# A change to a kernel

A Trainium2 kernel in Tile. Each change is traced through the code before it is run; then its result is given, and at the end why.

## The inputs

From the reference program:

~~~python
D_MODEL = 2048
BATCH = 1
SEQ = 256
DEPTH = 2
EPS = 1e-6
N_EVEN = (DEPTH + 1) // 2
N_ODD = DEPTH // 2
D_CONV = D_MODEL // 2
D_POOL = D_MODEL - D_CONV
CONV_WIDTH = 31
POOL_WINDOWS = (2, 4, 8, 16)
POOL_GROUPS = len(POOL_WINDOWS)
POOL_GROUP_DIM = D_POOL // POOL_GROUPS
D_IN = 2 * D_CONV + D_POOL
FOURIER_GROUPS = 8
FOURIER_GROUP_DIM = D_MODEL // FOURIER_GROUPS
D_FF = 4 * D_MODEL
PLE_DIM = 256
kernel_name = "hybrid_conv_pool_fourier_encoder"
_drawn_inputs = setup_inputs
def setup_inputs(seed: int = 0) -> dict:
    key = jax.random.key(seed)
    ks = iter(jax.random.split(key, 32))
    def w(shape, fan_in):
        return jax.random.normal(next(ks), shape, jnp.float32) * (fan_in ** -0.5)
    def gain(shape):
        return 1.0 + 0.1 * jax.random.normal(next(ks), shape, jnp.float32)
    def small(shape):
        return 0.02 * jax.random.normal(next(ks), shape, jnp.float32)
    return {
        "x": jax.random.normal(next(ks), (BATCH, SEQ, D_MODEL), jnp.float32),
        "p": jax.random.normal(next(ks), (DEPTH, BATCH, SEQ, PLE_DIM), jnp.float32),
        "ev_norm": gain((N_EVEN, D_MODEL)),
        "ev_w_in": w((N_EVEN, D_MODEL, D_IN), D_MODEL),
        "ev_conv_w": w((N_EVEN, CONV_WIDTH, D_CONV), CONV_WIDTH),
        "ev_conv_b": small((N_EVEN, D_CONV)),
        "ev_ln_g": gain((N_EVEN, D_CONV)),
        "ev_ln_b": small((N_EVEN, D_CONV)),
        "ev_pool_w": w((N_EVEN, POOL_GROUPS, POOL_GROUP_DIM, POOL_GROUP_DIM), POOL_GROUP_DIM),
        "ev_pool_scale": gain((N_EVEN, D_POOL)),
        "ev_w_out": w((N_EVEN, D_CONV + D_POOL, D_MODEL), D_CONV + D_POOL),
        "od_norm": gain((N_ODD, D_MODEL)),
        "od_w_out": w((N_ODD, D_MODEL, D_MODEL), D_MODEL),
        "mlp_norm": gain((DEPTH, D_MODEL)),
        "mlp_w1": w((DEPTH, D_MODEL, D_FF), D_MODEL),
        "mlp_w2": w((DEPTH, D_FF, D_MODEL), D_FF),
        "ple_norm": gain((DEPTH, D_MODEL)),
        "ple_w_gate": w((DEPTH, D_MODEL, D_MODEL), D_MODEL),
        "ple_w_proj": w((DEPTH, PLE_DIM, D_MODEL), PLE_DIM),
        "final_norm": gain((D_MODEL,)),
    }
def setup_inputs(seed=0):
    import zlib
    import numpy as np
    out = dict(_drawn_inputs(seed))
    spreads = {}
    factors = {'ev_conv_b': 4.056, 'ev_ln_b': 7.707, 'ple_norm': 3.903}
    for name, (base, spread) in spreads.items():
        noise = np.random.default_rng([zlib.crc32(name.encode()), seed]).standard_normal(out[name].shape)
        drawn = base * np.exp(spread * noise) if base else spread * noise
        out[name] = __import__('jax').numpy.asarray(drawn.astype(out[name].dtype))
    for name, factor in factors.items():
        out[name] = (out[name] * factor).astype(out[name].dtype)
    return out
~~~

## The kernel

This version passes the check below. Parts that the changes do not touch are left out, as marked.

~~~python
import math
from contextlib import ExitStack
import numpy as np
import concourse.bass as bass
import concourse.tile as tile
from concourse import mybir
from concourse.masks import make_identity
from concourse._compat import with_exitstack
F32 = mybir.dt.float32
F32R = mybir.dt.float32r
I32 = mybir.dt.int32
AF = mybir.ActivationFunctionType
ALU = mybir.AluOpType
AX = mybir.AxisListType
P = 128
D = 2048
S = 256
DC = 1024
FF = 8192
TAPS = 31
HALF = 15
EPS = 1e-6
LAYERS = 2
PAD = S + 2 * HALF
SE = S + 2
# ... lines 26 to 31 stand in the diff
PASSES_W_STAYS = ((0, 0), (0, 1), (1, 0))
class Weights:
    def __init__(self, nc, raw_pool, hl_pool, split_ahead, load_ahead):
        self.nc, self.raw_pool, self.hl_pool = nc, raw_pool, hl_pool
        self.split_ahead, self.load_ahead = split_ahead, load_ahead
        self.srcs, self.todo, self.raw, self.ready, self.last = [], [], {}, {}, {}
        self.loaded = self.split = self.used = 0
        self.hold = 10 ** 6
        self.raws = RAW_BUFS - 1
# ... lines 41 to 66 stand in the diff
        w = cols // pieces
        for i in range(pieces):
            self.nc.sync.dma_start(out=t[:, i * w:(i + 1) * w], in_=src[:, i * w:(i + 1) * w])
            if i == 0 and after_first:
                after_first()
        self.raw[self.loaded] = t
# ... lines 73 to 92 stand in the diff
            del self.raw[r]
# ... lines 94 to 100 stand in the diff
        more = True
        while more:
            more = False
            if self.loaded < to_load and len(self.raw) < self.raws:
                self.load()
                more = True
            if self.split < to_split and self.loaded >= self.sources_of(self.split):
                self.divide()
                more = True
    def next(self):
        self.run_ahead()
        self.used += 1
        return self.ready.pop(self.used - 1)
@with_exitstack
def encoder(ctx: ExitStack, tc: tile.TileContext, a, out: bass.AP):
    nc = tc.nc
    const = ctx.enter_context(tc.tile_pool(name="const", bufs=1))
    raw_pool = ctx.enter_context(tc.tile_pool(name="raw_pool", bufs=RAW_BUFS))
    hl_pool = ctx.enter_context(tc.tile_pool(name="hl_pool", bufs=4))
    act_pool = ctx.enter_context(tc.tile_pool(name="act_pool", bufs=10))
    work = ctx.enter_context(tc.tile_pool(name="work", bufs=2))
    small = ctx.enter_context(tc.tile_pool(name="small", bufs=2))
    mm_pool = ctx.enter_context(tc.tile_pool(name="mm_pool", bufs=3, space=bass.MemoryType.PSUM))
    sm_pool = ctx.enter_context(tc.tile_pool(name="sm_pool", bufs=2, space=bass.MemoryType.PSUM))
    ws = Weights(nc, raw_pool, hl_pool, 3, 2)
    def add_in(j):
        for c in range(4):
            ws.add(a["w_in"][j, c], pieces=4 if j == 0 else 1, lo="vector" if j < 1 or j == 1 and c < 2 else "gpsimd")
    def add_out(n, cs, lo):
        for c in cs:
            ws.add(a["ev_w_out"][n, c], lo=lo)
    for j in (0, 1, 2, 4, 3):
        add_in(j)
    ws.add(a["pool_mean"][0], cols=1024, lo="gpsimd")
    add_in(5)
    ws.add(a["pool_w"][0], cols=1024, lo="gpsimd")
    ws.add(a["pool_mean"][1], cols=1024, lo="gpsimd")
    add_out(0, (2,), "gpsimd")
    ws.add(a["pool_w"][1], cols=1024, lo="gpsimd")
    add_out(2, (2, 3), "gpsimd")
    add_out(0, (3,), "gpsimd")
    add_out(1, (2, 3), "gpsimd")
    add_out(3, (2, 3), "vector")
    for n, c in ((0, 0), (1, 0), (0, 1), (1, 1), (2, 0), (2, 1), (3, 0), (3, 1)):
        add_out(n, (c,), "vector")
# ... lines 146 to 175 stand in the diff
    for n in range(4):
        for c in range(4):
            ws.add(a["od_w_out"][n, c])
    add_mlp(1)
    add_ple(1)
    x = const.tile([P, 2, D], F32, name="x")
    vT = const.tile([P, P + 8 * TAPS], F32, name="vT")
    cwT = vT[:, P:].rearrange("p (c k) -> p c k", c=8)
    warm = small.tile([P, 1], F32, name="warm", tag="warm", bufs=1)
    nc.gpsimd.memset(warm, 0.0)
    nc.scalar.activation(warm, warm, AF.Sigmoid)
    nc.sync.dma_start(out=vT, in_=a["vecs"])
    x_in = [act_pool.tile([P, 4, S], F32, tag="act", name=f"x_in{c}") for c in range(4)]
    def load_x(c, k):
        nc.sync.dma_start(out=x_in[c][:, k], in_=a["xT"][c, :, k])
    load_x(0, slice(0, 2))
    ws.load(lambda: load_x(0, slice(2, 4)))
    for c in range(1, 4):
        load_x(c, slice(0, 4))
        if c < 3:
            ws.load()
    ident = const.tile([P, P], F32, name="ident")
# ... lines 198 to 204 stand in the diff
        return tc.manual_schedule(engines={mybir.EngineType.Activation, mybir.EngineType.DVE})
    def put_off(f, steps=4):
        later.append([steps, f])
    def tick():
        for entry in later[:]:
            entry[0] -= 1
            if entry[0] <= 0:
                later.remove(entry)
                entry[1]()
    def act_tile(name):
        return act_pool.tile([P, 2, 4, S], F32R, tag="act", name=name)
    def divide_psum(dst, src, scale):
        hi, lo = dst
        nc.scalar.activation(hi, src, AF.Identity if scale is not None else AF.Copy,
                             scale=1.0 if scale is None else scale)
        if scale is None:
            nc.vector.tensor_tensor(lo, src, hi.bitcast(F32), ALU.subtract)
        else:
            nc.vector.scalar_tensor_tensor(lo, src, scale, hi.bitcast(F32), ALU.mult, ALU.subtract)
    def rsqrt(y, v, scale, shape, pool, tags):
        m = pool.tile(shape, F32, name="rs_m", tag=tags[0])
        nc.vector.tensor_scalar(m, v, scale, EPS, ALU.mult, ALU.add)
        nc.vector.tensor_single_scalar(y.bitcast(I32), m.bitcast(I32), 1, ALU.logical_shift_right)
        nc.vector.tensor_scalar(y.bitcast(I32), y.bitcast(I32), -1.0, RSQRT_MAGIC, ALU.mult, ALU.add)
        for _ in range(3):
            q = pool.tile(shape, F32, name="rs_q", tag=tags[1])
            nc.vector.scalar_tensor_tensor(q, y, -0.5, y, ALU.mult, ALU.mult)
            nc.vector.tensor_tensor(q, q, m, ALU.mult)
            nc.vector.scalar_tensor_tensor(y, q, 1.5, y, ALU.add, ALU.mult)
    class Norm:
        def __init__(self, name, row, parts=4):
            self.name, self.row = name, row
            self.ssq = small.tile([P, 2, parts], F32, name=f"ssq_{name}", tag="ssq")
            if parts > 4:
                nc.vector.memset(self.ssq, 0.0)
            self.rstd = small.tile([P, 2], F32, name=f"rstd_{name}", tag="rstd")
            self.xT = [None] * 4
        def squares(self, c, ts=(0, 1), cols=slice(0, 512), at=None):
            at = c if at is None else at
            for t in ts:
                junk = work.tile([P, 512], mybir.dt.bfloat16, name="junk", tag="junk", bufs=1)
                nc.scalar.activation(junk[:, cols], x[:, t, c * 512 + cols.start:c * 512 + cols.stop], AF.Square,
                                     accum_out=self.ssq[:, t, at:at + 1])
        def finish(self, ts=slice(0, 2)):
            n = ts.stop - ts.start
            tot = small.tile([P, n], F32, name=f"tot_{self.name}", tag="tot")
            nc.vector.tensor_reduce(tot, self.ssq[:, ts], AX.X, ALU.add)
            rsqrt(self.rstd[:, ts], tot, 1.0 / D, [P, n], small, ("rm", "rq"))
        def scale(self, c, src, hs=(0, 1)):
            if hs[0] == 0:
                self.xT[c] = act_tile(f"xT_{self.name}_{c}")
            xt = self.xT[c]
            for h in hs:
                s = src(h)
# ... lines 259 to 265 stand in the diff
                    k = 4 * c + 2 * h + j
# ... lines 267 to 276 stand in the diff
        return [ps[:, :512], ps[:, 512:]]
    def rows_product(ps, acts, kts, first, last, w=None, ts=(0, 1), cols=slice(0, 512)):
# ... lines 279 to 293 stand in the diff
        for w, act in pairs:
            for sw, sa in PASSES_W_STAYS:
                nc.tensor.matmul(out_ps, lhsT=w[sw], rhs=act[sa], start=bank_first and i == 0,
                                 stop=i == n - 1, skip_group_check=True)
                i += 1
    def add_to_x(ps, n, scale=None):
        for t in range(2):
            xs = x[:, t, n * 512:(n + 1) * 512]
            if scale is None:
                nc.vector.tensor_tensor(xs, ps[:, t * 512:(t + 1) * 512], xs, ALU.add)
            else:
                nc.vector.scalar_tensor_tensor(xs, ps[:, t * 512:(t + 1) * 512], scale[:, t:t + 1], xs,
                                               ALU.mult, ALU.add)
    def halves(tile_, *idx):
        return tuple(tile_[(slice(None), h) + idx] for h in range(2))
    norm = Norm("ev", R_EV)
    with in_order():
        for c in range(4):
            def x_part(h):
                return x_in[c][:, 2 * h:2 * h + 2]
            if c == 0:
                norm.scale(c, x_part, (0,))
                ws.divide(lambda: norm.scale(c, x_part, (1,)))
            else:
                norm.scale(c, x_part)
                if c == 3:
                    ws.load()
                ws.divide()
            nc.scalar.activation(x_in[c], x_in[c], AF.Square)
            if c:
                nc.vector.tensor_tensor(x_in[0], x_in[0], x_in[c], ALU.add)
    cv = act_pool.tile([P, 8, S], F32, tag="act", name="cv")
    csum = work.tile([P, 2, S], F32, name="csum", tag="once", bufs=1)
    def first_rstd():
        tot = sm_pool.tile([P, 2], F32, tag="sm", name="tot_ev")
# ... lines 329 to 332 left out
        with tc.high_priority(offset=PRIO):
            rsqrt(norm.rstd, tot, DC / D, [P, 2], small, ("rm", "rq"))
    def conv_in(j):
        ps = psum_mm(f"ps_in{j}")
# ... lines 337 to 345 left out
        with tc.high_priority(offset=PRIO):
# ... lines 347 to 352 left out
    def conv(j, v):
# ... lines 354 to 357 left out
        vp = work.tile([P, 2, PAD], F32, name="vp", tag="vp")
# ... lines 359 to 361 left out
        accs = [sm_pool.tile([P, 512], F32, tag="sm", name=f"acc{j}{e}")[:, :S] for e in range(2)]
        for k in range(TAPS):
            for e, acc in enumerate(accs):
                ch = 2 * j + e
                src = vp[:, e, k:k + S]
# ... lines 367 to 376 left out
        ps = psum_mm(f"ps_pool{j}")
# ... lines 378 to 380 left out
        with tc.high_priority(offset=PRIO):
# ... lines 382 to 386 left out
        ps = psum_mm(f"ps_mean{j}").rearrange("p (e s) -> p e s", e=4)
# ... lines 388 to 392 left out
        with tc.high_priority(offset=PRIO):
# ... lines 394 to 398 left out
        ps = psum_mm(f"ps_pw{j}").rearrange("p (e s) -> p e s", e=4)
# ... lines 400 to 404 left out
        with tc.high_priority(offset=PRIO):
# ... lines 406 to 410 left out
        mean = sm_pool.tile([P, S], F32, tag="sm", name="ln_mean")
# ... lines 412 to 414 left out
        with tc.high_priority(offset=PRIO):
# ... lines 416 to 422 left out
    def layer_norm_swish(sq):
        var = sm_pool.tile([P, S], F32, tag="sm", name="ln_var")
        for e in range(2):
            nc.tensor.matmul(var, lhsT=ones, rhs=sq[:, e], start=e == 0, stop=e == 1)
        with tc.high_priority(offset=PRIO):
            rs = small.tile([P, S], F32, name="ln_rs", tag="ln_rs", bufs=1)
            rsqrt(rs, var, 1.0, [P, S], work, ("sr", "sv"))
            for j in range(2):
                y = act_tile(f"y_conv{j}")
                for e in range(4):
# ... lines 433 to 435 left out
                    sg = work.tile([P, S], F32, name="sg", tag="sr")
                    nc.scalar.activation(sg, cv[:, ch], AF.Sigmoid, scale=g, bias=b)
                    nc.vector.tensor_scalar(cv[:, ch], cv[:, ch], g, b, ALU.mult, ALU.add)
                    nc.vector.tensor_tensor(sg, sg, cv[:, ch], ALU.mult)
                    nc.scalar.activation(y[:, 0, e], sg, AF.Copy)
                    nc.vector.tensor_tensor(y[:, 1, e], sg, y[:, 0, e].bitcast(F32), ALU.subtract)
                ys[j] = y
    def pool_out(n):
        ps = psum_mm(f"ps_outp{n}")
        for c in (2, 3):
            rows_product(ps, ys[c], range(4), c == 2, c == 3)
        add_to_x(ps, n)
# ... lines 448 to 452 left out
    us.append(pool_in(1))
    ys = [None, None, pool_map(0, ms[0])]
    ms.append(pool_mix(1, us[1]))
    pss = [psum_mm("ps_out0")]
    rows_product(pss[0], ys[2], range(4), True, False)
    ys.append(pool_map(1, ms[1]))
    pool_out(2)
    rows_product(pss[0], ys[3], range(4), False, False)
    sq = layer_norm_mean()
    put_off(lambda: layer_norm_swish(sq), 4)
    pss.append(psum_mm("ps_out1"))
    for c in (2, 3):
        rows_product(pss[1], ys[c], range(4), c == 2, False)
    pool_out(3)
    norm = Norm("mlp0", R_MLP)
    for n in range(2):
        rows_product(pss[n], ys[0], range(4), False, False)
    for n in range(4):
        ps = pss[n] if n < 2 else psum_mm(f"ps_out{n}")
        for c in (1,) if n < 2 else (0, 1):
            rows_product(ps, ys[c], range(4), n > 1 and c == 0, c == 1)
        add_to_x(ps, n)
# ... lines 475 to 484 stand in the diff
        def w1(q):
            pss = [psum_mm(f"ps_h{i}_{q}{p}").rearrange("p (e s n) -> p e s n", e=2, s=2) for p in range(2)]
            for c in range(4):
                w = ws.next()
                blocks = [(p, e, kt, slice(kt * 512 + (2 * p + e) * P, kt * 512 + (2 * p + e + 1) * P))
                          for p in range(2) for e in range(2) for kt in range(4)]
                for p, e, kt, ch in blocks:
                    nc.tensor.matmul(pss[p][:, e], lhsT=w[:, 0, ch], rhs=norm.xT[c][:, :, kt],
                                     start=c == 0 and kt == 0, stop=False, skip_group_check=True)
                    if kt == 3 and e == 1:
                        tick()
                for p, e, kt, ch in blocks:
                    nc.tensor.matmul(pss[p][:, e, 1], lhsT=w[:, 1, ch], rhs=norm.xT[c][:, 0, kt],
# ... lines 498 to 552 stand in the diff
                for p in SEVEN[q % 2]:
                    if k % 2 == 0:
                        w = ws.next()
                    for kt in range(2):
                        for m, (s, j) in enumerate(PASSES_W_MOVES):
                            act = {1: h[:, s, kt, :P], 2: h[:, s, 2 + kt, :P], 4: h[:, s, 2 + kt, P:], 5: g[:, s, 0, kt],
                                   6: g[:, s, 1, kt], 7: g[:, s, 2, kt], 3: g[:, s, 3, kt]}[p]
                            col = (k % 2) * 1024 + kt * 512
                            nc.tensor.matmul(psum(p), lhsT=act, rhs=w[:, j, col:col + 512],
                                             start=q % 2 == 0 and kt == 0 and m == 0,
# ... lines 563 to 664 stand in the diff
    nc.gpsimd.memset(top.bitcast(F32), 0.0)
    for c in range(4):
        if c < 3:
            both = psum_mm(f"ps_z{c}").rearrange("p (g t d) -> p g t d", g=2, t=2)
            ps = [both[:, g] for g in range(2)]
        else:
            ps = [sm_pool.tile([P, 2, 256], F32, tag="sm", name=f"ps_z{c}{g}") for g in range(2)]
        for g in range(2):
            for k in range(2):
                for t in range(2):
                    for i, (s, m) in enumerate(PASSES_W_MOVES):
                        nc.tensor.matmul(ps[g][:, t], lhsT=norm.xT[c][:, s, 2 * g + k, t * P:(t + 1) * P],
# ... lines 677 to 679 left out
            tick()
            tick()
        z = act_pool.tile([P, 2, 2, 2, 256], F32R, tag="act", name=f"z{c}")
        for t in range(2):
            if c < 3:
                divide_psum(halves(z, slice(None), t), both[:, :, t], norm.rstd[:, t:t + 1])
            else:
                for g in range(2):
                    divide_psum(halves(z, g, t), ps[g][:, t], norm.rstd[:, t:t + 1])
# ... lines 689 to 691 left out
        zs.append(z)
    def mix(c):
        ps = psum_mm(f"ps_f{c}").rearrange("p (g s) -> p g s", g=2)
        for g in range(2):
            cols_product(ps[:, g, :SE], [
                (halves(zs[c], g, t, slice(odd * P, (odd + 1) * P)),
                 halves(dft, slice(512 + (2 * odd + t) * SE, 512 + (2 * odd + t + 1) * SE)))
                for odd in range(2) for t in range(2)], True)
        f = act_tile(f"f{c}")
        for rev, s in enumerate((slice(0, S), slice(S, 0, -1))):
            divide_psum(halves(f, slice(rev, 4, 2)), ps[:, :, s], None)
        fs.append(f)
    mix(0)
    mix(1)
    ps = sm_pool.tile([P, 512], F32, tag="sm", name="ps_top")[:, :SE]
    cols_product(ps, [(halves(top, t), halves(dft, slice(512 + t * SE, 512 + (t + 1) * SE))) for t in range(2)], True)
    tops = work.tile([8, 2, S], F32R, name="tops", tag="vp")
    divide_psum((tops[:, 0], tops[:, 1]), ps[:8, :S], None)
    ws.hold = len(ws.todo)
    ws.run_ahead()
    mix(2)
    mix(3)
    order.close()
    for g in range(8):
        nc.gpsimd.dma_start(out=fs[g // 2][0:1, :, 2 * (g % 2) + 1].bitcast(F32), in_=tops[g:g + 1].bitcast(F32))
    norm = Norm("mlp1", R_MLP + 16)
    for n in range(4):
        ps = psum_mm(f"ps_od{n}")
        for c in range(4):
            rows_product(ps, fs[c], range(4), c == 0, c == 3)
# ... lines 722 to 728 stand in the diff
    ov = out.rearrange("(t p) d -> p t d", p=P)
    def last(n, t, upto):
        if t is None:
            fin.squares(n)
            cols = slice(n * 512, (n + 1) * 512)
            for t in range(2):
                nc.vector.tensor_tensor(x[:, t, cols], x[:, t, cols], gfin[:, cols], ALU.mult)
            return
        with tc.high_priority(offset=PRIO):
            if t == 0:
                fin.squares(n, (t,))
            else:
                fin.squares(n, (t,), slice(upto - 256, upto), n + upto // 512)
            if upto < 512:
                return
            fin.finish(slice(t, t + 1))
            r = fin.rstd[:, t:t + 1]
            c = [x[:, t, i * 512:(i + 1) * 512] for i in range(4)]
            nc.vector.tensor_scalar(c[0], c[0], r, None, ALU.mult)
            nc.scalar.activation(c[1], c[1], AF.Copy, scale=r)
            nc.sync.dma_start(out=ov[:, t, :1024], in_=x[:, t, :1024])
# ... lines 750 to 756 stand in the diff
    return np.ascontiguousarray(w).reshape(nn // n, kk // k, P, k // P * n)
def _pool_mean():
    m = np.zeros((S, 4, S), np.float64)
    t = np.arange(S)
    for g, win in enumerate((2, 4, 8, 16)):
        lo = np.clip(t - win // 2, 0, S - 1)
        hi = np.clip(t + win // 2 - 1, 0, S - 1) + 1
        for s in range(S):
            m[lo[s]:hi[s], g, s] = 1.0 / (hi[s] - lo[s])
# ... lines 766 to 768 left out
def _dft():
# ... lines 770 to 774 left out
    parts = [m.reshape(2, P, -1).transpose(1, 0, 2).reshape(P, -1) / 16.0 for m in (ch, np.cos(ang * e), np.sin(ang * e))]
    return np.ascontiguousarray(np.concatenate(parts, axis=1)).astype(np.float32)
def _fourier_rows(w):
    order = np.concatenate([np.arange(129), 256 - np.arange(1, 128)])
    return w.reshape(8, 256, D)[:, order].reshape(D, D)
def kernel(**inputs):
# ... lines 781 to 787 left out
    proj = [i["ple_w_proj"][l].reshape(2, P, 4, 512).transpose(2, 1, 0, 3).reshape(4, P, 1024) for l in range(LAYERS)]
# ... lines 789 to 791 left out
    arrays = {
        "x": i["x"][0],
        "xT": i["x"][0].T.reshape(4, 4, P, S).transpose(0, 2, 1, 3),
# ... lines 795 to 803 left out
        "mlp_w1": np.stack([_tiles(i["mlp_w1"][l]) for l in range(LAYERS)]),
        "mlp_w2": np.stack([_tiles(i["mlp_w2"][l]) for l in range(LAYERS)]),
        "ple_w_gate": np.stack([_tiles(i["ple_w_gate"][l]) for l in range(LAYERS)]),
# ... lines 807 to 819 left out
~~~

## The check

Each version is built for the chip and then run in the instruction-level simulator with its race detector on. The run must end, and the outputs must be finite and agree with the reference within bounds. A version can fail by a data race, a semaphore race, a deadlock, NaN or inf, wrong values, a read of memory that it has not written, or a refusal by the build. The simulator fills memory that was never written with NaN and refuses most reads of bytes that still belong to an earlier tile. Tile gives a tile its slot at its first write; tiles of one tag take their slots in the order in which the code first writes them, while other ready work may be reordered; a deadlock over slots is found when the kernel is built.

## Change 1, to the kernel above

~~~diff
--- before.py
+++ after.py
@@ -26,6 +26,7 @@
 PRIO = 400
 RAW_BUFS = 4
 SEVEN = (1, 2, 5, 3, 6, 7, 4), (1, 5, 2, 6, 3, 7, 4)
+LATE_FIRST = 2, 3, 0, 1
 RSQRT_MAGIC = float(0x5F3759DF)
 R_EV, R_MLP, R_PLE, R_OD, R_CB, R_LG, R_LB, R_PS = 0, 16, 48, 80, 96, 104, 112, 120
 PASSES_W_MOVES = ((0, 0), (0, 1), (1, 0))
@@ -41,26 +42,31 @@
     def source(self, src, cols=2048, pieces=1):
         self.srcs.append((src, cols, pieces))
         return len(self.srcs) - 1
-    def made(self, steps, lo="vector"):
+    def made(self, steps):
         for step in steps:
             for r in (step[1][0], step[2][0]) if step[0] == "add" else (step[1][0],):
                 self.last[r] = len(self.todo)
-        self.todo.append((steps, lo))
+        self.todo.append(steps)
     def add(self, src, cols=2048, pieces=1, lo="vector"):
         r, w = self.source(src, cols, pieces), cols // pieces
-        self.made([("split", (r, i * w), i * w, w) for i in range(pieces)], lo)
-    def add_seven(self, tiles):
-        q, parts = 1024, []
+        self.made([("split", (r, i * w), i * w, w, lo) for i in range(pieces)])
+    def add_seven(self, tiles, aside):
+        q, parts, made_of = 1024, [], []
         for k, (x, y) in enumerate(tiles):
             x, y = self.source(x), self.source(y)
             made = {1: ((x, 0), []), 2: ((x, q), []), 3: ((y, q), []), 5: ((x, 0), [((x, 0), (y, 0))]),
                     6: ((x, 0), [((y, 0), (y, q)), ((x, 0), (y, q))]), 7: ((y, 0), []), 4: ((x, 0), [((x, 0), (x, q))])}
-            parts += [(p, *made[p]) for p in SEVEN[k]]
+            parts += [("gpsimd" if p in aside[k] else "vector", *made[p]) for p in SEVEN[k]]
         for k in range(0, len(parts), 2):
             two = list(enumerate(parts[k:k + 2]))
             adds = [("add", to, by, q) for _, (_, _, sums) in two for to, by in sums]
             two.sort(key=lambda part: (len(part[1][2]) > 0, part[0]))
-            self.made(adds + [("split", src, i * q, q) for i, (_, src, _) in two])
+            made_of.append(adds + [("split", src, i * q, q, lo) for i, (lo, src, _) in two])
+        for steps, later in zip(made_of, made_of[1:]):
+            if steps[0][0] == later[0][0] == "add" and later[0][1] != steps[-1][1]:
+                steps.insert(-1, later.pop(0))
+        for steps in made_of:
+            self.made(steps)
     def load(self, after_first=None):
         src, cols, pieces = self.srcs[self.loaded]
         t = self.raw_pool.tile([P, 2048], F32, tag="raw", name=f"raw{self.loaded}")
@@ -73,20 +79,16 @@
         self.loaded += 1
     def divide(self, after_first=None):
         n = self.split
-        steps, lo = self.todo[n]
+        steps = self.todo[n]
         hl = self.hl_pool.tile([P, 2, 2048], F32R, tag="hl", name=f"hl{n}")
-        for i, (what, (r, c), other, w) in enumerate(steps):
+        for i, (what, (r, c), other, w, *lo) in enumerate(steps):
             src = self.raw[r][:, c:c + w]
             if what == "add":
                 self.nc.vector.tensor_tensor(src, src, self.raw[other[0]][:, other[1]:other[1] + w], ALU.add)
                 continue
             to = slice(other, other + w)
             self.nc.scalar.activation(hl[:, 0, to], src, AF.Copy)
-            if lo == "dma":
-                self.nc.scalar.activation(hl[:, 1, to], hl[:, 0, to].bitcast(F32), AF.Copy, scale=-1.0)
-                self.nc.gpsimd.dma_start(out=hl[:, 1, to], in_=self.srcs[r][0][:, c:c + w], accum_op=ALU.add)
-            else:
-                getattr(self.nc, lo).tensor_tensor(hl[:, 1, to], src, hl[:, 0, to].bitcast(F32), ALU.subtract)
+            getattr(self.nc, lo[0]).tensor_tensor(hl[:, 1, to], src, hl[:, 0, to].bitcast(F32), ALU.subtract)
             if i == 0 and after_first:
                 after_first()
         for r in [r for r in self.raw if self.last[r] == n]:
@@ -94,7 +96,7 @@
         self.ready[n] = hl
         self.split += 1
     def sources_of(self, n):
-        return max(r for step in self.todo[n][0] for r in ((step[1][0], step[2][0]) if step[0] == "add" else (step[1][0],))) + 1
+        return max(r for step in self.todo[n] for r in ((step[1][0], step[2][0]) if step[0] == "add" else (step[1][0],))) + 1
     def run_ahead(self):
         to_split = min(len(self.todo), self.used + 1 + self.split_ahead, self.hold)
         to_load = self.sources_of(min(len(self.todo), self.used + 1 + self.split_ahead + self.load_ahead) - 1)
@@ -146,30 +148,40 @@
     def add_mlp(i):
         def w1(q):
             for c in range(4):
-                ws.add(a["mlp_w1"][i, q, c], lo="vector")
-        def w2(f, n):
-            for q in (2 * f, 2 * f + 1):
-                ws.add(a["mlp_w2"][i, n, q])
-        def pair(f):
-            ws.add_seven([(a["mlp_w2"][i, 0, q], a["mlp_w2"][i, 1, q]) for q in (2 * f, 2 * f + 1)])
+                ws.add(a["mlp_w1"][i, q, c], lo="vector" if q == 0 or c == 3 else "gpsimd")
+        def pair(f, n):
+            ws.add_seven([(a["mlp_w2"][i, n, q], a["mlp_w2"][i, n + 1, q]) for q in (2 * f, 2 * f + 1)],
+                         ((1, 2, 3, 7), (1, 2) if f < 7 else (1, 2, 3, 7)))
         w1(0)
         w1(1)
-        for f in range(8):
-            if f < 7:
-                w1(2 * f + 2)
-            w2(f, 2)
-            if f == 7:
-                pair(f)
-            w2(f, 3)
-            if f < 7:
-                pair(f)
-                w1(2 * f + 3)
+        for f in range(7):
+            w1(2 * f + 2)
+            pair(f, 0)
+            w1(2 * f + 3)
+            pair(f, 2)
+        for q in (14, 15):
+            for n in (2, 3):
+                ws.add(a["mlp_w2"][i, n, q], lo="gpsimd")
+        pair(7, 0)
     def add_ple(i):
-        for n in range(4):
-            parts = [(a["ple_w_gate"][i, n, c], 2048) for c in (2, 0, 1, 3)]
-            parts.insert(0 if n == 0 or i == LAYERS - 1 and n == 3 else 4, (a["ple_w_proj"][i, n], 1024))
-            for src, cols in parts:
-                ws.add(src, cols=cols)
+        def gate(n, cs, lo="vector"):
+            for c in cs:
+                ws.add(a["ple_w_gate"][i, n, c], lo=lo)
+        def proj(n, lo="vector"):
+            ws.add(a["ple_w_proj"][i, n], cols=1024, lo=lo)
+        proj(0, "gpsimd")
+        for cs, lo in (((2, 3), "gpsimd"), ((0, 1), "vector")):
+            for n in range(2):
+                gate(n, cs, lo)
+        proj(1)
+        gate(2, LATE_FIRST)
+        proj(2)
+        if i == LAYERS - 1:
+            proj(3)
+            gate(3, LATE_FIRST)
+        else:
+            gate(3, LATE_FIRST)
+            proj(3)
     add_mlp(0)
     add_ple(0)
     ws.add(a["dft"], cols=512 + 4 * SE)
@@ -198,7 +210,6 @@
     make_identity(nc, ident)
     ones = const.tile([P, P], F32, name="ones")
     nc.gpsimd.memset(ones, 1.0 / DC)
-    rows = const.tile([P, S], F32, name="rows")
     sums = const.tile([P, 4 * 512], F32, name="sums")
     later = []
     def in_order():
@@ -259,7 +270,7 @@
                 for j in range(2):
                     k = self.row + 4 * c + 2 * h + j
                     divide_psum((xt[:, 0, 2 * h + j], xt[:, 1, 2 * h + j]), s[:, j], vT[:, k:k + 1])
-        def chunk(self, c, steps=4):
+        def turn(self, c, h):
             def turned(h):
                 tr = sm_pool.tile([P, 2, S], F32, tag="sm", name=f"tr_{self.name}_{c}{h}")
                 for j in range(2):
@@ -267,10 +278,15 @@
                     for t in range(2):
                         nc.tensor.transpose(tr[:, j, t * P:(t + 1) * P], x[:, t, k * P:(k + 1) * P], ident)
                 return tr
+            self.scale(c, turned, (h,))
+        def chunk(self, c, steps=(4, 4), finish=None):
             self.squares(c)
-            put_off(lambda: self.scale(c, turned), steps)
-            if c == 3:
+            for h in range(2):
+                put_off(lambda h=h: self.turn(c, h), steps[h])
+            if c == 3 and finish is None:
                 self.finish()
+            elif finish:
+                put_off(self.finish, finish)
     def psum_mm(name):
         return mm_pool.tile([P, 1024], F32, tag="mm", name=name)
     def halved(ps):
@@ -279,15 +295,15 @@
         w = ws.next() if w is None else w
         if not isinstance(ps, list):
             ps = halved(ps)
-        for kt in kts:
-            for t in ts:
-                for i, (s, m) in enumerate(PASSES_W_MOVES):
-                    nc.tensor.matmul(ps[t][:, cols],
-                                     lhsT=acts[:, s, kt, t * P:(t + 1) * P],
-                                     rhs=w[:, m, kt * 512 + cols.start:kt * 512 + cols.stop],
-                                     start=first and kt == kts[0] and i == 0,
-                                     stop=last and kt == kts[-1] and i == 2)
-            tick()
+        steps = [(t, kt, sm) for sms in (((0, 0), (1, 0)), ((0, 1),)) for t in ts for kt in kts for sm in sms]
+        for i, (t, kt, (s, m)) in enumerate(steps):
+            nc.tensor.matmul(ps[t][:, cols],
+                             lhsT=acts[:, s, kt, t * P:(t + 1) * P],
+                             rhs=w[:, m, kt * 512 + cols.start:kt * 512 + cols.stop],
+                             start=first and kt == kts[0] and s == m == 0,
+                             stop=last and kt == kts[-1] and m == 1)
+            if (i + 1) % (len(steps) // len(kts)) == 0:
+                tick()
     def cols_product(out_ps, pairs, bank_first):
         n = len(pairs) * 3
         i = 0
@@ -475,10 +491,14 @@
         norm.chunk(n)
     def mlp(i, norm, after):
         hidden, forms = {}, {}
+        rows = small.tile([P, S], F32, name=f"rows{i}", tag="ln_rs", bufs=1)
+        more = work.tile([P, 1024], F32, name=f"sums15_{i}", tag="once", bufs=1)
+        most = [work.tile([P, 512], F32, name=f"sums{k}_{i}", tag="vp") for k in (7, 6)]
+        totals = {0: {5: [sums[:, :1024]], 7: [sums[:, 1024:]]}, 2: {5: [more], 7: most}}
         def scales():
             diag = work.tile([P, S], F32, name="diag", tag="sr")
             for t in range(2):
-                nc.vector.tensor_scalar(diag[:, t * P:(t + 1) * P], ident, norm.rstd[:, t:t + 1], None, ALU.mult)
+                nc.scalar.activation(diag[:, t * P:(t + 1) * P], ident, AF.Copy, scale=norm.rstd[:, t:t + 1])
             ps = sm_pool.tile([P, S], F32, tag="sm", name=f"ps_rows{i}")
             nc.tensor.matmul(ps, lhsT=ones, rhs=diag, start=True, stop=True)
             nc.scalar.activation(rows, ps, AF.Copy, scale=float(DC))
@@ -498,55 +518,63 @@
                                      start=False, stop=c == 3 and kt == 3, skip_group_check=True)
                     if kt == 3 and e == 1:
                         tick()
-            h, ss = act_tile(f"h{i}_{q}"), []
-            for p in range(2):
-                e = slice(2 * p, 2 * p + 2)
-                r = work.tile([P, 2, S], F32, name="relu", tag="sr")
-                s = work.tile([P, 2, S], F32, name="relu2", tag="sv")
+            ss = [work.tile([P, 2, S], F32, name="relu2", tag="sv") for p in range(2)]
+            for p, s in enumerate(ss):
+                r = work.tile([P, 2, S], F32, name="half", tag="sr")
                 with tc.high_priority(offset=PRIO):
                     nc.scalar.activation(r, pss[p][:, :, 1], AF.Copy)
                     nc.vector.tensor_tensor(s, pss[p][:, :, 0], r, ALU.add)
-                nc.vector.scalar_tensor_tensor(r, s, 0.0, rows.unsqueeze(1).broadcast_to([P, 2, S]), ALU.max, ALU.mult)
-                nc.scalar.activation(s, r, AF.Square)
-                nc.scalar.activation(h[:, 0, e], s, AF.Copy)
-                nc.vector.tensor_tensor(h[:, 1, e], s, h[:, 0, e].bitcast(F32), ALU.subtract)
-                ss.append(s)
-            g = act_pool.tile([P, 2, 4, 2, P], F32R, tag="act", name=f"g{i}_{q}")
-            a11, a21, a12, a22 = ss[0][:, :, :P], ss[0][:, :, P:], ss[1][:, :, :P], ss[1][:, :, P:]
-            u, v = (work.tile([P, 2, 2, P], F32, name=f"form{k}", tag="sr") for k in range(2))
-            nc.vector.tensor_tensor(v[:, 0], a11, a21, ALU.subtract)
-            nc.vector.tensor_tensor(u[:, 0], a22, a21, ALU.subtract)
-            nc.vector.tensor_tensor(u[:, 1], a11, u[:, 0], ALU.add)
-            nc.vector.tensor_tensor(v[:, 1], a12, u[:, 1], ALU.subtract)
-            for k, src in enumerate((u, v)):
-                to = slice(2 * k, 2 * k + 2)
-                nc.scalar.activation(g[:, 0, to], src, AF.Copy)
-                nc.vector.tensor_tensor(g[:, 1, to], src, g[:, 0, to].bitcast(F32), ALU.subtract)
-            hidden[q], forms[q] = h, g
-        def w2(f, n):
-            ps = psum_mm(f"ps_o{i}_{f}_{n}")
-            for q in (2 * f, 2 * f + 1):
-                rows_product(ps, hidden[q], range(4), q == 2 * f, q == 2 * f + 1)
-            add_to_x(ps, n)
-        def pair(f):
+            def rest():
+                h = act_tile(f"h{i}_{q}")
+                for s in ss:
+                    r = work.tile([P, 2, S], F32, name="relu", tag="sr")
+                    nc.vector.scalar_tensor_tensor(r, s, 0.0, rows.unsqueeze(1).broadcast_to([P, 2, S]), ALU.max, ALU.mult)
+                    nc.scalar.activation(s, r, AF.Square)
+                g = act_pool.tile([P, 2, 4, 2, P], F32R, tag="act", name=f"g{i}_{q}")
+                a11, a21, a12, a22 = ss[0][:, :, :P], ss[0][:, :, P:], ss[1][:, :, :P], ss[1][:, :, P:]
+                u, v = (work.tile([P, 2, 2, P], F32, name=f"form{k}", tag="sr") for k in range(2))
+                parts = [(s[:, :, to], h[:, :, 2 * p:2 * p + 2, to]) for p, (s, to) in enumerate(zip(
+                    ss, (slice(0, P if q < 14 else S), slice(0, S))))]
+                for s, to in parts:
+                    nc.scalar.activation(to[:, 0], s, AF.Copy)
+                nc.vector.tensor_tensor(v[:, 0], a11, a21, ALU.subtract)
+                nc.vector.tensor_tensor(u[:, 0], a22, a21, ALU.subtract)
+                nc.vector.tensor_tensor(u[:, 1], a11, u[:, 0], ALU.add)
+                nc.vector.tensor_tensor(v[:, 1], a12, u[:, 1], ALU.subtract)
+                for k, src in enumerate((u, v)):
+                    nc.scalar.activation(g[:, 0, 2 * k:2 * k + 2], src, AF.Copy)
+                for s, to in parts:
+                    nc.vector.tensor_tensor(to[:, 1], s, to[:, 0].bitcast(F32), ALU.subtract)
+                for k, src in enumerate((u, v)):
+                    to = slice(2 * k, 2 * k + 2)
+                    nc.vector.tensor_tensor(g[:, 1, to], src, g[:, 0, to].bitcast(F32), ALU.subtract)
+                hidden[q], forms[q] = h, g
+            return rest
+        def pair(f, n):
             tiles = {}
+            cols = n * 512
             def psum(p):
                 key, half = {1: ("a", 0), 5: ("a", 1), 2: ("b", 0), 3: ("b", 1), 7: ("c", 0), 6: ("c", 1), 4: ("d", 0)}[p]
                 if key not in tiles:
-                    name = f"ps_s{i}_{f}{key}"
+                    name = f"ps_s{i}_{f}{n}{key}"
                     tiles[key] = sm_pool.tile([P, 512], F32, tag="sm", name=name) if key == "d" else psum_mm(name)
                 return tiles[key][:, half * 512:(half + 1) * 512]
             def gather(p):
                 if p == 3:
-                    nc.vector.tensor_tensor(x[:, 0, :1024], tiles["b"], x[:, 0, :1024], ALU.add)
+                    to = x[:, 0, cols:cols + 1024]
+                    nc.vector.tensor_tensor(to, tiles["b"], to, ALU.add)
                 elif p == 4:
-                    nc.vector.tensor_tensor(x[:, 1, :512], tiles["d"], x[:, 1, :512], ALU.add)
+                    to = x[:, 1, cols:cols + 512]
+                    nc.vector.tensor_tensor(to, tiles["d"], to, ALU.add)
                 elif p in (5, 7):
-                    ps, to = (tiles["a"], sums[:, :1024]) if p == 5 else (tiles["c"], sums[:, 1024:])
-                    if f == 0:
-                        nc.scalar.activation(to, ps, AF.Copy)
-                    else:
-                        nc.vector.tensor_tensor(to, ps, to, ALU.add)
+                    at = 0
+                    for to in totals[n][p]:
+                        ps = tiles["a" if p == 5 else "c"][:, at:at + to.shape[-1]]
+                        at += to.shape[-1]
+                        if f == 0:
+                            nc.scalar.activation(to, ps, AF.Copy)
+                        else:
+                            nc.vector.tensor_tensor(to, ps, to, ALU.add)
             k = 0
             for q in (2 * f, 2 * f + 1):
                 h, g = hidden[q], forms[q]
@@ -563,102 +591,121 @@
                                              stop=q % 2 == 1 and kt == 1 and m == 2)
                     tick()
                     k += 1
-                    if q % 2 and p in (6, 7, 4):
-                        for done in {6: (5,), 7: (3,), 4: (7, 4)}[p]:
+                    if q % 2 and p in (3, 4):
+                        for done in {3: (5, 3), 4: (7, 4)}[p]:
                             gather(done)
-        def pair_end():
-            m1, m5, m7, m6 = (sums[:, k * 512:(k + 1) * 512] for k in range(4))
-            c11, c12, c21, c22 = (x[:, t, n * 512:(n + 1) * 512] for t in range(2) for n in range(2))
+        def pair_end(n, between=None):
+            m1, m5 = (totals[n][5][0][:, k * 512:(k + 1) * 512] for k in range(2))
+            m7, m6 = totals[n][7] if n else (sums[:, k * 512:(k + 1) * 512] for k in (2, 3))
+            c11, c12, c21, c22 = (x[:, t, k * 512:(k + 1) * 512] for t in range(2) for k in (n, n + 1))
             add, sub = ((lambda to, p, q, op=op: nc.vector.tensor_tensor(to, p, q, op)) for op in (ALU.add, ALU.subtract))
             add(c11, c11, m1)
             sub(m6, m6, m1)
             sub(c21, c21, m6)
             add(c21, c21, m7)
-            after.chunk(0, 10)
+            if between:
+                between()
             sub(m5, m6, m5)
             add(c12, c12, m5)
             add(c22, c22, m5)
             sub(c22, c22, m7)
-            after.chunk(1, 13)
         put_off(scales, 10)
         ws.raws = RAW_BUFS
-        w1(0)
-        w1(1)
-        for f in range(8):
-            if f < 7:
-                w1(2 * f + 2)
-            w2(f, 2)
-            if f < 7:
-                w2(f, 3)
-                pair(f)
-                w1(2 * f + 3)
-                continue
-            pT = embedding(i)
-            after.chunk(2)
-            pair(f)
-            with tc.high_priority(offset=PRIO):
-                pair_end()
-            w2(f, 3)
-            after.chunk(3, 8)
-        return pT
+        w1(0)()
+        w1(1)()
+        with in_order():
+            for f in range(7):
+                rest = w1(2 * f + 2)
+                pair(f, 0)
+                put_off(rest, 1)
+                rest = w1(2 * f + 3)
+                pair(f, 2)
+                put_off(rest, 1)
+            put_off(lambda: pair_end(2), 2)
+            pss = {n: psum_mm(f"ps_o{i}_{n}") for n in (2, 3)}
+            for q in (14, 15):
+                for n in (2, 3):
+                    rows_product(pss[n], hidden[q], range(4), q == 14, q == 15)
+                    if (q, n) == (14, 2):
+                        pT = embedding(i)
+                    if q == 15:
+                        add_to_x(pss[n], n)
+                        after.chunk(n, {2: (7, 14), 3: (16, 16)}[n], 0)
+            pair(7, 0)
+            put_off(lambda: pair_end(0, lambda: after.chunk(0, (6, 7), 0)), 2)
+            put_off(lambda: after.chunk(1, (9, 10), 13), 2)
+            pe = psum_mm(f"ps_e{i}_0")
+            rows_product(pe, pT, range(2), True, True)
+        return pT, pe
     def embedding(i):
         pt = work.tile([P, 2, S], F32, name="pt", tag="sv")
         nc.sync.dma_start(out=pt, in_=a["pT"][i])
         pT = act_pool.tile([P, 2, 2, S], F32R, tag="act", name=f"pT{i}")
-        divide_psum(halves(pT), pt, None)
+        nc.scalar.activation(pT[:, 0], pt, AF.Copy)
+        nc.gpsimd.tensor_tensor(pT[:, 1], pt, pT[:, 0].bitcast(F32), ALU.subtract)
         return pT
-    def embed(i, pT, norm, after, gate_chunk=None, order=None):
-        for n in range(4):
-            final = gate_chunk is not None and n == 3
-            if final:
+    def embed(i, pT, pe, norm, after, gate_chunk=None, order=None):
+        def gated(n, pe, pg, t, cols=slice(0, 512)):
+            xs = x[:, t, n * 512 + cols.start:n * 512 + cols.stop]
+            with tc.high_priority(offset=PRIO):
+                g = work.tile([P, 512], F32, name="gate", tag="sr")[:, cols]
+                nc.scalar.activation(g, pg[t][:, cols], AF.Sigmoid, scale=norm.rstd[:, t:t + 1])
+                nc.vector.tensor_tensor(g, pe[t][:, cols], g, ALU.mult)
+                nc.vector.tensor_tensor(xs, xs, g, ALU.add)
+        def done(n, pe, pg):
+            for t in range(2):
+                gated(n, halved(pe), halved(pg), t)
+            if gate_chunk is not None:
+                gate_chunk(n, None, None)
+            else:
+                after.chunk(n)
+        pes, pgs = [pe], []
+        for c in LATE_FIRST:
+            if c in (2, 0):
+                late = c == 0
+                for n in range(2):
+                    if not late:
+                        pgs.append(psum_mm(f"ps_g{i}_{n}"))
+                    for k in (c, c + 1):
+                        rows_product(pgs[n], norm.xT[k], range(4), k == 2, k == 1)
+                    if late and n == 0:
+                        done(0, pes[0], pgs[0])
+        pes.append(psum_mm(f"ps_e{i}_1"))
+        rows_product(pes[1], pT, range(2), True, True)
+        done(1, pes[1], pgs[1])
+        for n in range(2, 4):
+            if gate_chunk is not None and n == 3:
                 pg = [psum_mm(f"ps_g{i}_{n}{k}") for k in range(3)]
                 pe = [sm_pool.tile([P, 512], F32, tag="sm", name=f"ps_e{i}_{n}{t}") for t in range(2)]
                 rows_product(pe, pT, range(2), True, True)
-            else:
-                pg = psum_mm(f"ps_g{i}_{n}")
-                pe = psum_mm(f"ps_e{i}_{n}")
-                if n == 0:
-                    rows_product(pe, pT, range(2), True, True)
-            if n == 3:
-                ws.hold = ws.used + 7
-            pe, pg = (halved(k) if not isinstance(k, list) else k for k in (pe, pg))
-            def gated(t, cols=slice(0, 512), pg=pg):
-                xs = x[:, t, n * 512 + cols.start:n * 512 + cols.stop]
-                with tc.high_priority(offset=PRIO):
-                    g = work.tile([P, 512], F32, name="gate", tag="sr")[:, cols]
-                    nc.scalar.activation(g, pg[t][:, cols], AF.Sigmoid, scale=norm.rstd[:, t:t + 1])
-                    nc.vector.tensor_tensor(g, pe[t][:, cols], g, ALU.mult)
-                    nc.vector.tensor_tensor(xs, xs, g, ALU.add)
-            if final:
+                pg = [halved(k) for k in pg]
                 w = [ws.next() for _ in range(4)]
-                for k, c in enumerate((2, 0, 1, 3)):
-                    rows_product(pg[:1], norm.xT[c], range(4), k == 0, k == 3, w[k], (0,))
-                gated(0)
+                for k, c in enumerate(LATE_FIRST):
+                    rows_product([pg[0][0], None], norm.xT[c], range(4), k == 0, k == 3, w[k], (0,))
+                gated(n, pe, pg[0], 0)
                 gate_chunk(n, 0, 512)
                 for h in range(2):
                     cols = slice(h * 256, (h + 1) * 256)
-                    for k, c in enumerate((2, 0, 1, 3)):
-                        rows_product([None, pg[1 + h]], norm.xT[c], range(4), k == 0, k == 3, w[k], (1,), cols)
-                    gated(1, cols, [None, pg[1 + h]])
+                    for k, c in enumerate(LATE_FIRST):
+                        rows_product(pg[1 + h], norm.xT[c], range(4), k == 0, k == 3, w[k], (1,), cols)
+                    gated(n, pe, pg[1 + h], 1, cols)
                     gate_chunk(n, 1, cols.stop)
-            else:
-                for k, c in enumerate((2, 0, 1, 3)):
-                    rows_product(pg, norm.xT[c], range(4), k == 0, k == 3)
-                if n:
-                    rows_product(pe, pT, range(2), True, True)
-                if order is not None and n == 3:
-                    order.enter_context(in_order())
-                for t in range(2):
-                    gated(t)
-                if gate_chunk is not None:
-                    gate_chunk(n, None, None)
-                else:
-                    after.chunk(n)
+                continue
+            pg = psum_mm(f"ps_g{i}_{n}")
+            pe = psum_mm(f"ps_e{i}_{n}")
+            if n == 3:
+                ws.hold = ws.used + 7
+            for k, c in enumerate(LATE_FIRST):
+                rows_product(pg, norm.xT[c], range(4), k == 0, k == 3)
+            rows_product(pe, pT, range(2), True, True)
+            if order is not None and n == 3:
+                order.enter_context(in_order())
+            done(n, pe, pg)
     nple = Norm("ple0", R_PLE)
-    pT = mlp(0, norm, nple)
+    pT, pe = mlp(0, norm, nple)
     norm = Norm("od", R_OD)
     order = ctx.enter_context(ExitStack())
-    embed(0, pT, nple, norm, order=order)
+    embed(0, pT, pe, nple, norm, order=order)
     dft = ws.next()
     zs, fs = [], []
     top = work.tile([P, 2, 2, P], F32R, name="top", tag="once", bufs=1)
@@ -722,7 +769,7 @@
         add_to_x(ps, n)
         norm.chunk(n)
     nple = Norm("ple1", R_PLE + 16)
-    pT = mlp(1, norm, nple)
+    pT, pe = mlp(1, norm, nple)
     gfin = act_pool.tile([P, D], F32, tag="act", name="gfin")
     nc.scalar.dma_start(out=gfin, in_=a["final_norm"].partition_broadcast(P))
     fin = Norm("fin", None, 5)
@@ -750,7 +797,7 @@
             nc.vector.scalar_tensor_tensor(c[3], c[3], r, gfin[:, 1536:], ALU.mult, ALU.mult)
             nc.scalar.activation(c[2], c[2], AF.Copy, scale=r)
             nc.sync.dma_start(out=ov[:, t, 1024:], in_=x[:, t, 1024:])
-    embed(1, pT, nple, None, last)
+    embed(1, pT, pe, nple, None, last)
 def _tiles(w, k=512, n=512):
     kk, nn = w.shape
     w = w.reshape(kk // k, k // P, P, nn // n, n).transpose(3, 0, 2, 1, 4)
~~~

### Trace

1. The hunks, in order.
 - `LATE_FIRST` is a constant.
 - `Weights` moves `lo` into each split step, drops the DMA form, and lets `add_seven` shift adds between `hl` tiles.
 - The queue order changes in `add_mlp` and `add_ple`.
 - `rows` leaves `const`. It returns in tag `ln_rs`; `more` goes to `once` and `most` to `vp`.
 - `chunk` is turned by halves, and `rows_product` has a new pass order.
 - `w1` returns a deferred `rest`; `pair` and `pair_end` take `n`; the mlp loop runs under `in_order()`.
 - `embed` holds two gate tiles and receives `pe`.

2. `add_seven`: are the shifted adds still correct? `SEVEN` gives the tiles [1,2] [5,3] [6,7] [4,1'] [5',2'] [6',3'] [7',4'].
 - Tile 1 is add x0+=y0, split (y,q), split (x,0). Tile 2 begins with add (y,0)+=(y,q), and (y,0) differs from (x,0), so it enters tile 1 before the last split. x0 has already taken the old y0, and 3 reads (y,q), which is unchanged.
 - Tile 2 against 3: both name (x,0), so nothing moves.
 - Tile 3 against 4: add (x',0)+=(y',0) enters after the split of 1' and before the split of 4. Product 1' therefore reads the plain x'. Tile 4 now starts with a split, so nothing moves into it. Tile 5 against 6 names the same target.
 - Every split sees the intended sum.

3. Do `last` and `sources_of` follow? `self.made(steps)` runs after the shifting. Tile 3 needs y', while tile 4 alone names only x', so `sources_of` dips. With `used+5` at tile 4, the splits end at `used+3`, which is tile 2. One step later the look-ahead is tile 5, which names y'. Tile 3 is thus loaded when needed. Raw tiles there are x, x', y', with y released at tile 2, against `RAW_BUFS` = 4. The tuple unpacking `w, *lo` accepts four-element adds and five-element splits.

4. Does the algebra hold on columns n=2,3? With plain B, C21 = M4+M1-M6+M7. The a11 terms cancel, a22 leaves xq and a21 leaves x0. C12 = M3+M6-M1-M5, with M3=(a12-u1)yq, gives a11y0+a12yq. C22 = M6-M1-M5-M7 gives a21y0+a22yq. No sign depends on n. `totals[2][7]` is (k7, k6); tile "c" has 7 in half 0 and 6 in half 1, so `at` 0 and 512 match. f=0 writes both by Copy before any add.

5. Queue against use. The mlp queues w1(0), w1(1), seven times (w1, 7 tiles, w1, 7 tiles), then q14 n2, n3, q15 n2, n3, then 7 tiles, and the body takes exactly that. `proj(0)` goes to `pe`. Gates follow as n0 c2,3; n1 c2,3; n0 c0,1; n1 c0,1, then proj(1), as the `LATE_FIRST` loop reads them. n=2 is gates then proj. n=3 is gates then proj in layer 0, and proj then gates in the last layer. All match. `ws.hold = ws.used + 7` still precedes five items and `dft`.

6. `rows_product` flags. For each t, the first step is kt 0 with (0,0), `start` true. The (0,1) pass comes last with `stop` at the last kt. Each t has its own 2 KiB bank, and the 256-column halves use separate tiles, so no start clears a live group. Ticks: len(steps)/len(kts) = 3*len(ts), which gives len(kts) ticks.

7. Deferred work: is anything read before it is made?
 - `w1` ticks 16 times, so `scales` at 10 precedes `w1(0)()`.
 - rest(2f+2) runs at the first tick of w1(2f+3), and rest(2f+3) at the first tick of the next w1. pair(f+1,0) follows both.
 - rest(15) runs at the first tick of the q14,n2 product, and hidden[15] is read two products later.
 - pair_end(2) runs at its second tick, before `squares(2)`.
 - Chunk 2 turns at 7 and 14: 4 ticks in (15,3), then inside pair(7,0). Chunk 3 at 16 has two left after the 14 ticks of pair(7,0), so the `pe` product's two ticks fire it, then pair_end(0) and chunk 1.
 - In `embed`, c=2,3 give 16 ticks. xT[0] comes at 6,7, xT[1] at 9,10 and finish at 13. c=0 begins after 16, and `done(0)` later reads `rstd`.

8. Does h leave unwritten bytes that are read? For q<14, p=0 writes only tokens `:P`. Products 1 and 2 read `:P`, and 4 reads `2 + kt, P:` from p=1, which is full. For q=14,15 the slice is S, covering `rows_product`. All of g is written by u and v.

9. Slots of `act` (10). During rest(2f+2): four xT, h and g of 2f and 2f+1, and two new, exactly 10. At rest(2f+3) the previous four are finished. The tail holds at most h14, g14, h15, g15, pT and four new xT: 9. `embed(0)` holds at most 4+1+3 = 8. `sv` holds the two `ss`; rest(q-1) is traced before they are rewritten, and `pt` comes after rest(15). `sr`: both relu tiles are finished at Square, before `v` and `u`. All older accessors are earlier in code.

10. PSUM slots and the ordered region. Pair uses a, b, c (three `mm`) and d (`sm`). Gather at p=3 frees a and b, gather at p=4 frees c and d. At q=15, p=3 the products 1, 5, 2 and 3 are complete; at 4, 6 and 7 are. `pss` takes two slots, released before pair(7,0). Then pe, pg0, pg1 fill three, and `done(0)` frees two before `ps_e1`. Three final gates start after `done(2)`. Turns use one `sm` beside d. With ACT and DVE ordered in the mlp, every dependency found there points backwards in the code, `hl` included: item u+3 reuses the slot of u-1. No cycle appears.

11. The reused single tags. `ln_rs`: the norm's `rs` is over before rows0, and rows0 ends at rest(15). `once`: csum, more0, `top`, more1, each after the last read of the former. `vp` holds only `most` in the mlp, and `tops` falls between layers.

12. Space in bytes, from printed tiles. Const 16384+1504+512+512+8192 = 27104. Raw 32768, hl 65536, act 81920. Work: 1024+4096+4608+4096+4096 = 17920. Small about 1440. The sum is 226688 against 229376 active. The old sum was 225664, so the growth is 1024 (`once` +2048, `rows` -1024). The Trainium skill's SBUF page gives about 208 KiB after scratch, yet the old version is already beyond that and builds, so that reserve is evidently not taken here in full. Left-out tiles keep this margin from being exact.

13. Operands. GpSimd touches only raw, hl, pt and pT, all in SBUF, as the PSUM page demands. Vector operations have at most one PSUM input. Copy with a [P,1] scale appears in `last` too. `add_to_x` and `gather` read whole finished banks.

14. Weighing. No fault is found. The riskiest new access is rest(2f+2) taking the ninth and tenth `act` slots beside live h, g and xT; it is closed by `put_off(rest, 1)` after each pair. What remains is the 1 KiB of space and unseen tags. The forecast is a pass.

Verdict before the run: it passes the check (chance of passing: 82 in 100).

### Result

The version passed the check. It also gave the right result on a Trainium2 chip.

## Why change 1 passed

A near version deadlocked:

~~~text
DeadlockException: Deadlock detected!
Tile top_8078 (needed by I-8079, InstMemset from kernel.py::711) is waiting for a slot of tag 'once' of pool 'work' (bufs=1); all of that tag's slots are held by sums15_0_2096.
Tile pt_6993 (needed by I-6994, InstDMACopy from kernel.py::641) is waiting for a slot of tag 'sv' of pool 'work' (bufs=2); all of that tag's slots are held by relu2_6848, relu2_6849.
If the tiles on a line above must be live at the same time, raise bufs= for their tag or give some of them another tag.
  line 862, in kernel: with tile.TileContext(nc) as tc, tc.manual_schedule(engines={mybir.EngineType.PE, mybir.EngineType.SP}):
~~~

From that version to this one:

~~~diff
--- before.py
+++ after.py
@@ -623,9 +623,10 @@
                 put_off(rest, 1)
             put_off(lambda: pair_end(2), 2)
-            pT = embedding(i)
             pss = {n: psum_mm(f"ps_o{i}_{n}") for n in (2, 3)}
             for q in (14, 15):
                 for n in (2, 3):
                     rows_product(pss[n], hidden[q], range(4), q == 14, q == 15)
+                    if (q, n) == (14, 2):
+                        pT = embedding(i)
                     if q == 15:
                         add_to_x(pss[n], n)
~~~

The easiest break is tag `sv` of pool `work` (bufs=2) at the tail of `mlp`. Its two slots hold the `relu2` tiles of q=15 until `rest` has read them, and `rest` was only put off by one tick after `pair(6, 2)`. That tick comes inside the first `rows_product`, for (14, 2). The line `if (q, n) == (14, 2): pT = embedding(i)` stands after that product, so `rest` has been written and `pt` takes a slot that earlier code releases.

The near version called `embedding(i)` before the tick that runs `rest` of q=15. Under `in_order()` the ACT copy `nc.scalar.activation(pT[:, 0], pt, AF.Copy)` then preceded `nc.scalar.activation(s, r, AF.Square)` in `rest`. The copy needed `pt`, `pt` needed a `relu2` slot, and that slot needed the later ACT work. The message names `pt_6993` and `relu2_6848, relu2_6849`. The other line, `top_8078` behind `sums15_0_2096`, is likely a consequence: `pair_end(2)`, the last reader of that tile, sits behind the stuck `rest` on DVE.

The deciding rule combines code and message: on an engine kept in code order, an instruction may not need a tile whose slot is freed only by later code on that engine, even where, as with `pt`, another queue makes the tile's first write. The check and the chip run both passed.

The trace in hindsight. The forecast was right. Step 9 decided it with "pt comes after rest(15)", resting on step 7's "rest(15) runs at the first tick of the q14,n2 product". Recounted: one tick is due, that product gives four, and `embedding(i)` follows it. Step 13's list of what GpSimd touches leaves out, among others, the `nc.gpsimd.memset` calls on `warm`, `ones` and `top`, which are also in SBUF. Step 14 named the `act` slots as the riskiest access and passed over `sv`, where the near version failed. Step 11 treated `once` by order of last reads, which holds here. The result settles step 12's space doubt: 226688 of 229376 bytes, a sum step 12 itself calls inexact, did fit. Steps 12 and 14 rested in part on left-out tiles.

To carry over. When a block is deferred by ticks inside a region whose engines keep code order, find the tick that runs it, and check that no new tile of a tag whose slots are all still held, some by that block, is first written before that tick.
